# A change to a kernel

A Trainium2 kernel in raw Bass. Each change is traced through the code before it is run; then its result is given, and at the end why.

## The inputs

From the reference program:

~~~python
D_MODEL = 1024
BATCH = 1
SEQ = 512
DEPTH = 2
N_EVEN = (DEPTH + 1) // 2
N_ODD = DEPTH // 2
GLA_HEADS = 4
GLA_DK = 64
GLA_DV = 128
GLA_GATE_RANK = 16
GLA_GATE_TAU = 16.0
GLA_CHUNK = 64
DSA_HEADS = 4
DSA_HEAD_DIM = 128
IDX_HEADS = 8
IDX_DIM = 64
DSA_TOPK = 256
POOL_WINDOWS = (2, 4, 8, 16)
POOL_GROUPS = 4
POOL_CH = 128
SB_HEADS = 4
SB_HEAD_DIM = 128
BLOCK_Q = 128
ROPE_THETA = 10000.0
NORM_EPS = 1e-6
D_FF = ((8 * D_MODEL + 3 * 256 - 1) // (3 * 256)) * 256
AB_SPLITS = (GLA_HEADS * GLA_DK, GLA_HEADS * GLA_DK, GLA_HEADS * GLA_DV, GLA_GATE_RANK,
             GLA_HEADS * GLA_DV,
             DSA_HEADS * DSA_HEAD_DIM, DSA_HEADS * DSA_HEAD_DIM, DSA_HEADS * DSA_HEAD_DIM,
             IDX_HEADS * IDX_DIM, IDX_DIM, IDX_HEADS)
AB_IN = sum(AB_SPLITS)
D_MIX_AB = GLA_HEADS * GLA_DV + DSA_HEADS * DSA_HEAD_DIM
CD_SPLITS = (POOL_GROUPS * POOL_CH, SB_HEADS * SB_HEAD_DIM, SB_HEADS * SB_HEAD_DIM,
             SB_HEADS * SB_HEAD_DIM)
def setup_inputs(seed=0):
    out = dict(first_inputs(seed))
    for name, value in second_inputs(seed + 1).items():
        if name != "x":
            out[name + "_2"] = value
    for name, value in third_inputs(seed + 2).items():
        if name != "x":
            out[name + "_3"] = value
    return out
def setup_inputs(seed=0):
    import zlib
    import numpy as np
    out = dict(_drawn_inputs(seed))
    spreads = {}
    factors = {'gla_gate_b': 8.0,
     'dsa_q_norm': 3.217,
     'dsa_k_norm': 3.867,
     'ctx_3': 8.0,
     'c_ctx_3': 8.0,
     'b_mod_3': 8.0,
     'g_pre_mix_3': 7.602,
     'g_post_mix_3': 7.729,
     'g_pre_mlp_3': 7.663,
     'g_post_mlp_3': 8.0,
     'ret_decay_logit_3': 8.0,
     'sgu_w_s_3': 3.231,
     'sgu_b_s_3': 8.0,
     'sgu_norm_3': 8.0,
     'w_branch_a_3': 3.412,
     'w_branch_b_3': 3.709}
    for name, (base, spread) in spreads.items():
        noise = np.random.default_rng([zlib.crc32(name.encode()), seed]).standard_normal(out[name].shape)
        drawn = base * np.exp(spread * noise) if base else spread * noise
        out[name] = __import__('jax').numpy.asarray(drawn.astype(out[name].dtype))
    for name, factor in factors.items():
        out[name] = (out[name] * factor).astype(out[name].dtype)
    return out
~~~

## The kernel

This version passes the check below. Parts that the changes do not touch are left out, as marked.

~~~python
from contextlib import ExitStack, contextmanager
import numpy as np
import concourse.bass as bass
from concourse import mybir
F32 = mybir.dt.float32
F32R = mybir.dt.float32r
I32 = mybir.dt.int32
ALU = mybir.AluOpType
ACT = mybir.ActivationFunctionType
AX = mybir.AxisListType
P = 128
S = 512
D = 1024
KD = D // P
# ... lines 15 to 24 left out
RING = 4
SLOT = 8 * P
ADA_RING = 4
POOL = 58
SPLIT_RING = 2
ACT_ROWS = 8
TRIG = (12, 13, 10, 11)
FIRST_ROWS = (0, 2, 4, 6, 8, 14, 16, 18, 20, 22, 24, 26, 28, 34, 36, 38)
# ... lines 33 to 83 left out
def late_constants():
# ... lines 85 to 89 left out
    cols = np.tile(np.arange(64, dtype=np.float32), S // 64)
    freqs = (np.float32(10000.0) ** (-np.arange(32, dtype=np.float32) / 32)).astype(np.float32)
    ang = np.concatenate([rows[:, None] * freqs, cols[:, None] * freqs], axis=-1).astype(np.float64).T
# ... lines 93 to 105 left out
VECTORS = [
    ("mix_norm", 2 * D), ("ffn_norm", 2 * D), ("ada_b", 2 * 6 * D), ("gla_gate_b", 256), ("gla_out_norm", P),
    ("dsa_q_norm", P), ("dsa_k_norm", P), ("pool_scale", 4 * P), ("sb_q_norm", P), ("sb_k_norm", P),
    ("norm_mix_2", 2 * D), ("norm_ffn_2", 2 * D), ("norm_final_2", D), ("m_conv_w_2", 4 * D), ("m_conv_b_2", D),
    ("m_head_norm_2", D), ("c_b_in_2", 2 * D), ("c_dw_w_2", CONV * D), ("c_dw_b_2", D), ("c_ln_g_2", D),
    ("c_ln_b_2", D), ("c_b_out_2", D), ("f_conv_w_2", 2 * 3 * 2 * FF), ("f_conv_b_2", 2 * 2 * FF),
    ("b_mod_3", 6 * D), ("g_pre_mix_3", D), ("g_post_mix_3", D), ("g_pre_mlp_3", D), ("g_post_mlp_3", D),
# ... lines 113 to 118 left out
STAGES = [
    ("iq", "feat", 4, 8), ("ik", "feat", 1, 8), ("dv", "tok", 4, 8), ("gv", "tok", 4, 8), ("gq", "feat", 2, 8),
# ... lines 121 to 148 left out
def projection_keys():
    keys = []
    for name, kind, tiles, _ in STAGES:
        keys += [(name, t) for t in range(tiles)]
        if name == "ik":
            keys += [("iw", t) for t in range(NB)] + [("glow", 0)]
        if name == "mqk":
# ... lines 156 to 162 stand in the diff
    for t in range(1, 10):
        k += [("stat_d", t - 1)] if t <= 8 else []
        k += [("rot_d", t - 2)] if t >= 2 else []
    k += [("kdt", t) for t in range(2)] + [("att", h) for h in range(4)]
    units = [(b, h) for b in range(NB) for h in range(4)]
# ... lines 168 to 172 left out
    k += [("ss", 1), ("bc", 1), ("ss", 2), ("bc", 2)]
    k += [("stat_s", t) for t in range(8)] + [("z", 0, j) for j in range(NB)]
    for slot in range(SB_SLOTS):
# ... lines 176 to 180 left out
    k += [("ss", 3), ("bc", 3), ("ss", 4), ("bc", 4)]
    k += [("acol", 0)]
    for slot in range(10):
# ... lines 184 to 190 left out
    k += [("ss", 5), ("bc", 5), ("ss", 6), ("bc", 6), ("ssc", 0), *(("dw", t) for t in range(KD)), ("lnm", 0), ("lnv", 0), ("ss", 7), ("bc", 7)]
    k += [("ss", 8), ("ss", 9), ("bc", 9), ("bc", 8)]
# ... lines 193 to 198 left out
    k += [("ssy", 0), ("ss", 10), ("bc", 10), ("ssy", 1)]
# ... lines 200 to 226 left out
class Ring:
    def __init__(self, banks, full, empty, keys):
        self.banks, self.full_sem, self.empty_sem = banks, full, empty
        self.number = {key: n for n, key in enumerate(keys)}
# ... lines 231 to 236 left out
    def filled(self, key):
        return self.full_sem, self.number[key] + 1
    def emptied(self, key):
        n = self.number[key]
        return self.empty_sem[n % RING], n // RING + 1
class Chip:
    def __init__(self, nc, ctx, dram):
        self.dram = dram
        def sb(name, shape, dt=F32):
            return ctx.enter_context(nc.sbuf_tensor(name, shape, dt))
        def sem(name):
            return ctx.enter_context(nc.semaphore(name))
# ... lines 249 to 252 left out
        with ExitStack() as rows:
            self.ada = rows.enter_context(nc.sbuf_tensor("ada_ring", [P, (ADA_RING - 1) * D], F32))
            self.cond = rows.enter_context(nc.sbuf_tensor("cond", [P, 2 * D], F32))
        self.late_r = sb("late_rounded", [P, (ADA_RING + 1) * D], F32R)
        self.sq_const = sb("squares", [P, len(SQUARES) * P])
        self.other = sb("others", [P, sum(v.shape[1] for v in other_constants().values())])
        self.vec = sb("vectors", [P, NV])
# ... lines 260 to 263 left out
        self.mod = sb("mod", [P, 4 * 48])
        self.gain = sb("gain", [P, 9 * 8])
        self.acc = sb("ada_acc", [P, 8])
        self.small = sb("small", [P, 208])
# ... lines 268 to 276 left out
        with ExitStack() as mlstm:
            mlstm.enter_context(nc.sbuf_tensor("below_m_lo", [P, (KD + 36) * S], F32))
# ... lines 279 to 285 left out
        self.sgu_w = self.cond[:, 3 * S:4 * S]
        self.sgu_b = self.cond[:, 2 * S:3 * S]
        banks = [ctx.enter_context(nc.psum_tensor(n, [P, RING, S], F32)) for n in ("proj_banks", "mix_banks")]
        self.proj = Ring(banks[0], sem("proj_full"), [sem(f"proj_empty{i}") for i in range(RING)], projection_keys())
        self.mix = Ring(banks[1], sem("mix_full"), [sem(f"mix_empty{i}") for i in range(RING)], mixing_keys())
        self.landed = [sem(f"w_landed{i}") for i in range(RING)]
        self.first_rows = [sem(f"first_row{i}") for i in range(len(FIRST_ROWS))]
        self.ada_landed = [sem(f"ada_landed{i}") for i in range(ADA_RING)]
# ... lines 294 to 300 stand in the diff
            "p_head", "hm_ready", "hsq_ready", "den_abs", "u_ready", "u_centred", "u_sq", "u_normed", "u_act",
            "x_ready", "r_normed", "ctx_sq", "ctx_scaled", "hc_ready", "final_sq", "final_summed", "final_sum", "vs_var", "vs_std", "vs_ready", "lg_abs", "lg_ready", "table_arg", "table_ready",
            "pr_ready", "sgu_ready", "merged", "relu_ready", "mlp_raw", "mlp_hi", "mlp_mid", "y_sq", "y_summed", "out_ready", "out_stored",
        )}
        self.first_chunk, n = {}, 0
        self.first_split, m = {}, 0
        for s in STAGES:
            self.first_chunk[s[0]] = n
# ... lines 309 to 312 left out
    def T(self, i, n=1):
        return self.pool[:, i * S:(i + n) * S]
    def X(self, k):
        return self.x[:, k * S:(k + 1) * S]
    def H(self, k):
        return self.h[:, k * S:(k + 1) * S]
    def ada_slot(self, row):
        q = row % ADA_RING
        if q < ADA_RING - 1:
            return self.ada[:, q * D:(q + 1) * D]
        return self.cond[:, D:2 * D] if row < 80 else self.T(56, 2)
    def ada_has_landed(self, row):
        return self.ada_landed[row % ADA_RING], 16 * (row // ADA_RING + 1)
    def last_mid(self, n, raw=None, rows=None):
        raw, rows = raw or self.relu_raw, rows or self.ada
# ... lines 328 to 332 left out
    def late_tile(self, i):
        src = self.ada if i < 4 else self.cond
        return src[:, (i % 4) * S:(i % 4 + 1) * S]
# ... lines 336 to 357 left out
    def ctx(self, k):
        return self.ada[:, k * CTX:(k + 1) * CTX]
    def q_scale(self, h):
        return self.small[:, 192 + NB * h:192 + NB * (h + 1)]
    def k_scale(self, h):
        return self.small[:, 176 + NB * h:176 + NB * (h + 1)]
    def ctx_square(self, k):
        return self.cond[:, k * CTX:(k + 1) * CTX]
# ... lines 366 to 369 left out
    def m_limit(self, h):
        return self.cond[:, (h % 2) * S:(h % 2 + 1) * S]
    def m_floor(self, h):
        return self.cond[:, (2 + h % 2) * S:(3 + h % 2) * S]
# ... lines 374 to 390 left out
    def const(self, name):
        at = 0
        for k, v in other_constants().items():
            if k == name:
                return self.other[:, at:at + v.shape[1]]
            at += v.shape[1]
        raise KeyError(name)
    def v(self, name, k=0, n=1):
        return self.vec[:, VCOL[name] + k:VCOL[name] + k + n]
    def m(self, layer, part, k=0, n=1):
        at = 48 * layer + 8 * part + k
        return self.mod[:, at:at + n]
    def g(self, use, k=0, n=1):
        return self.gain[:, 8 * use + k:8 * use + k + n]
    def slot(self, chunk):
        i = chunk % RING
        return self.w[:, i * SLOT:(i + 1) * SLOT]
# ... lines 408 to 415 left out
    def link(self, ins):
        self.done(ins, self.chain)
    def done(self, ins, sem):
        ins.then_inc(sem, 1)
        self.eng.wait_ge(sem, self.next(sem))
# ... lines 421 to 425 left out
MODULATED = {0: (0, 0, 0, 1), 1: (1, 0, 3, 2), 2: (2, 1, 0, 3), 3: (3, 1, 3, 4), 9: (4, 2, 0, 6), 10: (5, 2, 3, 7)}
NORM_OF = {stage: r for r, stage in NORM_AFTER.items()}
PLAIN = {4: ("norm_mix_2", 0), 5: ("norm_ffn_2", 0), 6: ("norm_mix_2", 8), 7: ("norm_ffn_2", 8)}
PLAIN_SPLIT = (4, 5, 7)
SQ0, RSTD = 44, 54
def stat_count(norm):
    return norm if norm < 9 else norm - 1
def h_count(norm, k):
# ... lines 434 to 444 stand in the diff
    for stage in STAGES:
        name, kind, tiles, kt = stage
        first, total = c.first_chunk[name], chunks_of(stage)
        if kt == FT:
            split = c.first_split[name]
            with sp.Fori(0, 2) as i:
                for q in range(12):
                    sp.wait_ge(s["w_split"], i * 12 + (split + q - RING + 1))
                    w = pieces(kt)[q % 3] * P
                    src = d["w_" + name][bass.ds(i * 4 + q // 3, 1)].rearrange("o p f -> p (o f)")[:, (q % 3) * SLOT:(q % 3) * SLOT + w]
                    sp.dma_start(c.slot(first + q)[:, 0:w], src).then_inc(c.landed[(first + q) % RING], 16)
            continue
        looped = kind in ("loop", "branch")
# ... lines 458 to 465 stand in the diff
            use0 = proj.number[(name, 0)]
            with sp.Fori(1, total // RING) as i:
                for q in range(RING):
                    if kind == "branch":
                        if q < 3:
                            sp.wait_ge(s["w_split"], 3 * (i - 1) + (c.first_split[name] + q + 1))
                        else:
                            sp.wait_ge(proj.full_sem, 6 * (i - 1) + (use0 + 6))
                    elif name in SPLIT:
                        sp.wait_ge(s["w_split"], RING * (i - 1) + (c.first_split[name] + q + 1))
                    else:
                        sp.wait_ge(proj.full_sem, use0 + (RING // per) * (i - 1) + q // per + 1)
                    sp.dma_start(c.slot(first + q), d["w_" + name][bass.ds(i * RING + q, 1)].rearrange("o p f -> p (o f)")) \
                        .then_inc(c.landed[(first + q) % RING], 16)
    for k in range(KD):
        sp.wait_ge(s["out_ready"], k + 1)
        sp.dma_start(d["out"][k * P:(k + 1) * P, :], c.X(k)).then_inc(s["out_stored"], 16)
    sp.wait_ge(s["out_stored"], 16 * KD)
def chunk_use(c, chunk):
    name = [s[0] for s in STAGES if c.first_chunk[s[0]] <= chunk][-1]
    if name in SPLIT and (name != "br" or (chunk - c.first_chunk[name]) % 4 < 3):
        n = chunk - c.first_chunk[name]
        return c.sem["w_split"], c.first_split[name] + (n if name != "br" else 3 * (n // 4) + n % 4) + 1
    _, kind, tiles, kt = STAGE[name]
    n = chunk - c.first_chunk[name]
# ... lines 491 to 498 left out
def gpsimd_program(nc, pool, c):
    d, s = c.dram, c.sem
    row = lambda ap: ap.partition_broadcast(P)
    pool.dma_start(c.cond[:, 0:D], row(d["c"])).then_inc(s["c_loaded"], 16)
    for dst, src in (
        (c.T(31).bitcast(I32), row(d["positions"])),
        (c.wsmall[:, :], d["w_small"]), (c.gate_up[:, :], d["gla_gate_up"]), (c.m_bias[:, :], d["m_bias"]),
    ):
        pool.dma_start(dst, src).then_inc(s["setup"], 16)
    def modulation(first, count):
        dram = first + len(FIRST_ROWS)
        for q in range(ADA_RING):
            if first > 0:
                pool.wait_ge(s["ada_used"], first + q - ADA_RING + 1)
            pool.dma_start(c.ada_slot(first + q), d["ada"][dram + q]).then_inc(c.ada_landed[q], 16)
        with pool.Fori(1, count // ADA_RING) as i:
            for q in range(ADA_RING):
# ... lines 516 to 523 stand in the diff
    ):
        pool.dma_start(dst, src).then_inc(s["late"], 16)
    pool.wait_ge(s["gla_ready"], 2)
    modulation(32, 48)
    pool.wait_ge(*c.proj.filled(("up0", 2 * FT - 1)))
    pool.dma_start(c.pool_w, d["pool_w"]).then_inc(s["pool_loaded"], 16)
    pool.wait_ge(s["ada_used"], 80)
    pool.dma_start(c.cond[:, 0:D], row(d["c_3"])).then_inc(s["cond_loaded"], 16)
    pool.dma_start(c.cond[:, D:2 * D], row(d["c_ctx_3"])).then_inc(s["cond_loaded"], 16)
    modulation(80, 48)
    pool.wait_ge(s["m_lo_ready"], KD)
    pool.dma_start(c.ada[:, 0:KD * CTX].rearrange("p (k t) -> p k t", k=KD), d["ctx"].rearrange("(k p) t -> p k t", p=P)).then_inc(s["ctx_loaded"], 16)
    pool.wait_ge(*c.proj.filled(("dn2", 7)))
    for t in range(KD):
        for n, k in enumerate(range(CONV - PE_TAPS[t], CONV)):
# ... lines 539 to 542 left out
    pool.wait_ge(*c.mix.filled(("ss", 9)))
# ... lines 544 to 548 left out
def tensor_program(nc, pe, c):
    s, proj, mix, T, H = c.sem, c.proj, c.mix, c.T, c.H
    mm = nc.tensor.matmul
    def open_bank(ring, key):
        pe.wait_ge(*ring.may_fill(key))
        return ring.bank(key)
    def feature_tile(name, t, rhs, n=S, ready=None):
        bank = open_bank(proj, (name, t))
        per = pieces(STAGE[name][3])
        k = 0
        for q, size in enumerate(per):
            chunk = c.first_chunk[name] + t * len(per) + q
            pe.wait_ge(*c.chunk_landed(chunk))
            for i in range(size):
                if ready is not None:
                    pe.wait_ge(*ready(k))
                last = mm(bank[:, 0:n], c.slot(chunk)[:, i * P:(i + 1) * P], rhs(k), start=k == 0, stop=k == sum(per) - 1)
                k += 1
        last.then_inc(proj.full_sem, 1)
    def first_pair(name, r, lo):
        split0 = c.first_split[name]
        keep_clock(open_bank(proj, (name, 0)))
        for k in range(KD):
            pe.wait_ge(s["h_rounded"], 8 * SPLIT_NORMS.index(r) + k + 1)
            w = slice(k * P, (k + 1) * P)
# ... lines 574 to 579 left out
        for t in range(2):
            for k in range(KD):
                pe.wait_ge(s["h_ready"], h_count(r, k))
                last = mm(proj.bank((name, t)), c.hi(split0 + t)[:, k * P:(k + 1) * P], lo(k), start=False, stop=k == KD - 1)
            last.then_inc(proj.full_sem, 1)
    def pair_step(name, k, hi, lo, first=0):
        split0, w = c.first_split[name], slice(k * P, (k + 1) * P)
        for t in range(2):
            bank = open_bank(proj, (name, t)) if k == first else proj.bank((name, t))
            if k == first:
# ... lines 590 to 594 left out
    def split_loop(name, hi, lo, ready, norm=None, started=False):
# ... lines 596 to 598 left out
        def four_tiles(i, first=0):
            for j in range(first, 4):
# ... lines 601 to 603 left out
                for q, size in enumerate(per):
                    n = j * len(per) + q
                    pe.wait_ge(s["w_split"], i * (4 * len(per)) + (split0 + n + 1))
                    for b in range(size):
                        if j == 0 and ready is not None and ready(k) is not None:
                            pe.wait_ge(*ready(k))
# ... lines 610 to 625 left out
        bank, n = open_bank(proj, (name, t)), c.first_split[name] + t
# ... lines 627 to 650 left out
    def token_tiles(name, part, lhs, toks=4, between=None):
        for q in range(4):
            chunk = c.first_chunk[name] + 4 * part + q
# ... lines 654 to 664 left out
    def sum_squares(key, ready, tile, count, n=S, first=0, end=None):
        bank = open_bank(mix, key) if first == 0 else mix.bank(key)
        for k in range(first, end or count):
            pe.wait_ge(*ready(k))
            last = mm(bank[:, 0:n], c.square("ones"), tile(k), start=k == 0, stop=k == count - 1)
        if end is None:
# ... lines 671 to 677 left out
    def norm(r):
        n = stat_count(r)
        if r > 0:
            keep_clock(open_bank(mix, ("ss", r)))
# ... lines 682 to 690 left out
        if r > 0:
            keep_clock(open_bank(mix, ("bc", r)))
        pe.wait_ge(s["rstd_ready"], r + 1)
        spread_rows(r, 1)
    def row_sums(r, squares, first, last):
        bank = (open_bank(mix, ("ss", r)) if first else mix.bank(("ss", r)))[0:4, 0:P]
        for j in range(NB):
            ins = mm(bank, c.const("pick")[:, 4 * j:4 * j + 4], squares[:, j * P:(j + 1) * P], start=first and j == 0,
# ... lines 699 to 701 left out
    def spread_rows(r, at):
        bank = open_bank(mix, ("bc", r))
        for j in range(NB):
            last = mm(bank[:, j * P:(j + 1) * P], c.const("sel")[0:4, j * P:(j + 1) * P], T(RSTD)[0:4, at * P:(at + 1) * P], start=True, stop=True)
        last.then_inc(mix.full_sem, 1)
    def swap(key, name, src):
        mm(open_bank(mix, key), c.square(name), src, start=True, stop=True).then_inc(mix.full_sem, 1)
    def h_ready(r):
        return lambda k: (s["h_ready"], h_count(r, k))
    def h_tok(k, t):
        return c.h[:, k * S + t * P:k * S + (t + 1) * P]
# ... lines 713 to 724 stand in the diff
                bank = open_bank(proj, ("iw", n))
                for k in range(KD):
                    last = mm(bank[:, 0:8], h_tok(k, n), c.wsmall[:, 32 * k + 16:32 * k + 24], start=k == 0, stop=k == 7)
                last.then_inc(proj.full_sem, 1)
            bank = open_bank(proj, ("glow", 0))
            for k in range(KD):
                last = mm(bank[0:16, :], c.wsmall[:, 32 * k:32 * k + 16], H(k), start=k == 0, stop=k == 7)
            last.then_inc(proj.full_sem, 1)
    def value_half(n):
        q, half = n // 2, n % 2
        chunk = c.first_chunk["dv"] + q
        pe.wait_ge(*c.chunk_landed(chunk))
        for t in range(2 * half, 2 * half + 2):
# ... lines 738 to 742 left out
    pe.wait_ge(s["iq_ready"], 5)
# ... lines 744 to 757 left out
    for name in ("gq", "gk"):
        for t in range(STAGE[name][2]):
            feature_tile(name, t, H)
    def gla_transpose(t):
        if t == 0:
            pe.wait_ge(s["gla_ready"], 2)
        bank = open_bank(mix, ("kdt", t))
# ... lines 765 to 767 left out
    def gla_scores(h):
        bank, r = open_bank(mix, ("att", h)), 64 * (h % 2)
        for n in range(NB):
            w = slice(n * P, (n + 1) * P)
# ... lines 772 to 775 left out
        bank = open_bank(mix, ("kv", t, e))
# ... lines 777 to 782 left out
    def gla_values(h):
# ... lines 784 to 786 left out
        bank = open_bank(mix, ("o", h))
        for n in range(NB):
            w = slice(n * P, (n + 1) * P)
# ... lines 790 to 797 left out
        bank = proj.bank(("gr", t)) if half else open_bank(proj, ("gr", t))
# ... lines 799 to 830 left out
    for t in range(10):
# ... lines 832 to 842 left out
        if 2 <= t <= 5:
            pe.wait_ge(s["head_normed"], t - 1)
# ... lines 845 to 858 left out
    pe.wait_ge(s["head_roped"], 8)
# ... lines 860 to 898 left out
    def stick_scores(h):
        pe.wait_ge(s["head_normed"], 4 + h + 1)
# ... lines 901 to 904 left out
    def stick_sums(h):
        pe.wait_ge(s["sp_ready"], h + 1)
        sp = T(34 + 3 * (h % 2), 3)
# ... lines 908 to 919 left out
        bank = open_bank(mix, ("sb", h))
# ... lines 921 to 930 left out
        if slot in SB_SCORES:
            stick_scores(SB_SCORES[slot])
        if slot in SB_SUMS:
            stick_sums(SB_SUMS[slot])
        if slot in SB_VALUES:
# ... lines 936 to 944 left out
        bank, squares = open_bank(mix, ("stat_s", t - 1)), T(20 + (t - 1) % 2)
# ... lines 946 to 972 left out
        bank = open_bank(proj, key)
# ... lines 974 to 978 left out
    bank = open_bank(mix, ("acol", 0))
    for j in range(NB):
        last = nc.tensor.transpose(bank[:, 4 * j:4 * j + 4], T(29)[0:4, j * P:(j + 1) * P], c.square("ident")[0:4, 0:4])
# ... lines 982 to 1039 left out
        bank = open_bank(mix, ("dw", t - 1))
# ... lines 1041 to 1073 left out
    for t in range(9):
        if t < 8:
            if t == 0:
                pe.wait_ge(s["h_ready"], h_count(9, KD - 1))
# ... lines 1078 to 1082 left out
    pe.wait_ge(s["head_roped"], 16)
# ... lines 1084 to 1118 left out
        bank = open_bank(mix, ("four", t))
# ... lines 1120 to 1124 left out
        bank = open_bank(mix, ("sgu", t))
# ... lines 1126 to 1135 left out
    with pe.Fori(0, 4) as i:
        for j in range(12):
# ... lines 1138 to 1151 left out
            at = (0, 4, 6)[g - 3]
            for k, src in enumerate(srcs):
                last = mm(proj.banks[:, u % RING, :], c.slot(ch)[:, (at + k) * P:(at + k + 1) * P], src,
# ... lines 1155 to 1161 left out
    sum_squares(("ssy", 1), lambda k: (s["y_summed"], KD - 2) if k == 0 else proj.emptied(("dnr", KD - 1)), lambda k: H((4, y_square(KD - 1))[k]), 2)
ATT = (16, 20, 21, 9)
TRI = (0, 512, 896, 1152, 1280)
RP = (24, 25, 26, 53, 54, 55)
MIXED_M = 12
def scalar_program(nc, act, c):
    s, proj, mix, T, H, X = c.sem, c.proj, c.mix, c.T, c.H, c.X
    st = Steps(act, s["act_chain"])
    def f(out, in_, func, **kw):
        return nc.scalar.activation(out, in_, func, **kw)
    def copy_out(ring, key, dst, func=ACT.Copy, rows=P, n=S, **kw):
        act.wait_ge(*ring.filled(key))
        st.last(f(dst, ring.bank(key)[0:rows, 0:n], func, **kw), ring.emptied(key))
    eps = c.const("eps")
    def root(key, dst, count, n=S):
        copy_out(mix, key, dst, ACT.Sqrt, n=n, scale=1.0 / count, bias=eps)
    def round_h(r, k):
        act.wait_ge(s["h_raw"], 8 * PLAIN_SPLIT.index(r) + k + 1)
        st.done(f(c.norm_hi(r, k), H(k), ACT.Copy), s["h_rounded"])
    def round_chunk(name, n):
        split, chunk = c.first_split[name] + n, c.first_chunk[name] + n
# ... lines 1183 to 1189 left out
    def round_ahead(name, i, j):
        split, chunk = c.first_split[name] + j + SPLIT_RING, c.first_chunk[name] + j + SPLIT_RING
        act.wait_ge(c.landed[chunk % RING], i * 16 + 16 * (chunk // RING + 1))
        st_round(f(c.hi(split), c.slot(chunk), ACT.Copy))
    def round_down(layer):
        for n in range(SPLIT_RING, 3 * KD):
# ... lines 1196 to 1202 left out
            if layer == 3 and n >= 3 * KD - KD:
                k = n - 3 * KD + KD
                act.wait_ge(s["ctx_scaled"], k + 1)
                st.done(f(c.ctx(k), c.ctx(k), ACT.Identity, scale=c.g(6, k), bias=c.m(3, 0, k)), s["hc_ready"])
# ... lines 1207 to 1212 left out
            if k == KD - 1:
                prepare(NORM_OF[name])
            square(NORM_OF[name], k)
    def set_table(func):
# ... lines 1217 to 1223 stand in the diff
            act.wait_ge(s["x_ready"], KD + k + 1)
        st.done(f(T(SQ0 + k), X(k), ACT.Square), s["sq_ready"])
        if r == 8:
            st.done(f(H(k), X(k), ACT.Square, scale=c.v("norm_final_2", k)), s["final_sq"])
# ... lines 1228 to 1231 left out
    def norm(r):
# ... lines 1233 to 1235 left out
                    prepare(r)
                square(r, k)
        act.wait_ge(*mix.filled(("ss", r)))
        ins = f(T(RSTD)[0:4, 0:P], mix.bank(("ss", r))[0:4, 0:P], ACT.Sqrt, scale=1.0 / D, bias=eps[0:4, :])
# ... lines 1240 to 1246 stand in the diff
                round_h(r, k)
    def final_norms():
        act.wait_ge(s["final_sum"], 1)
        both = T(RSTD)[0:4, 2 * P:3 * P]
        f(both, both, ACT.Sqrt, scale=1.0 / D, bias=c.const("eps_squared")[0:4, :]).then_inc(s["final_sum"], 1)
        f(T(RSTD)[0:4, 0:P], mix.bank(("ss", 8))[0:4, 0:P], ACT.Sqrt, scale=1.0 / D, bias=eps[0:4, :]).then_inc(mix.emptied(("ss", 8))[0], 1)
        shift_and_round(9)
    def shift_and_round(r):
        use, layer, part, ready = MODULATED[r]
        act.wait_ge(s["mod_ready"], ready)
        for k in range(KD):
            act.wait_ge(s["xn_ready"], 8 * list(MODULATED).index(r) + k + 1)
            if r in SPLIT_NORMS:
                st.done(f(c.norm_hi(r, k), H(k), ACT.Identity, bias=c.m(layer, part, k)), s["h_rounded"])
            else:
                f(H(k), H(k), ACT.Identity, bias=c.m(layer, part, k)).then_inc(s["h_ready"], 1)
    def head_stat(ring, key, raw, sq, scale=1.0):
# ... lines 1264 to 1270 stand in the diff
    act.wait_ge(s["constants"], 16 * 2)
    norm(0)
# ... lines 1273 to 1282 stand in the diff
        copy_out(proj, ("iw", n), c.small[:, 8 + 8 * n:16 + 8 * n], n=8, scale=(8 ** -0.5) * (64 ** -0.5))
    copy_out(proj, ("glow", 0), T(53)[0:16, :], rows=16)
    n = 0
    for b in range(1, NB):
        for h in range(8):
            if n >= 2:
                act.wait_ge(s["idx_used"], n - 1)
            copy_out(mix, ("idx", b, h), T(20 + n % 2)[:, 0:P * (b + 1)], ACT.Relu, n=P * (b + 1))
            n += 1
    for t in range(4):
        copy_out(proj, ("dv", t), T(34 + t))
    for t in range(2):
        act.wait_ge(*mix.filled(("gate", t)))
        f(T(54 + t), mix.bank(("gate", t)), ACT.Identity, bias=c.v("gla_gate_b", t))
        st.last(f(T(56 + t), mix.bank(("gate", t)), ACT.Abs, bias=c.v("gla_gate_b", t)), mix.emptied(("gate", t)))
    st.link(f(T(56, 2), T(56, 2), ACT.Exp, scale=-1.0))
    st.done(f(T(56, 2), T(56, 2), ACT.Ln, bias=c.const("one")), s["gate_ready"])
    for t in range(4):
        copy_out(proj, ("gv", t), T(30 + t))
    for t in range(2):
        copy_out(proj, ("gq", t), T(26 + t), scale=64 ** -0.5)
    for t in range(2):
        copy_out(proj, ("gk", t), T(28 + t))
    for n in range(2, 4):
        trig(n)
    for t in range(2):
        act.wait_ge(s["span_ready"], t + 1)
# ... lines 1310 to 1313 left out
        last = T(56 + t).rearrange("p (n c) -> p n c", c=CHUNK)[:, :, CHUNK - 1:CHUNK]
        st.done(f(c.small[:, 40 + 8 * t:48 + 8 * t].unsqueeze(2), last, ACT.Exp, scale=1 / 16), s["decay_ready"])
    for t in range(9):
        if 2 <= t < 4:
            act.wait_ge(s["head_normed"], t - 1)
# ... lines 1319 to 1326 left out
    for t in range(2):
        copy_out(mix, ("kdt", t), T(14 + t))
# ... lines 1329 to 1331 left out
    def gla_evict(key):
# ... lines 1333 to 1335 left out
        if kind == "stat_o":
            copy_out(mix, ("stat_o", 0), T(52)[:, 0:P], ACT.Sqrt, n=P, scale=1.0 / P, bias=eps)
        if kind == "gr" and key[2] == 1:
            copy_out(proj, ("gr", t), T(22 + t))
    units = [(b, h) for b in range(NB) for h in range(4)]
    for n in range(len(units) + 2):
        if n < 16:
# ... lines 1343 to 1345 left out
            st.done(f(z, z, ACT.Exp, scale=c.q_scale(h)[:, b:b + 1], bias=c.small[:, 56 + n % 2:57 + n % 2],
                      accum_out=c.small[:, 58 + n % 2:59 + n % 2]), s["p_ready"])
# ... lines 1348 to 1386 left out
    for t in range(9):
        if t < 8:
            if 2 <= t < 4:
                act.wait_ge(s["head_normed"], 4 + t - 1)
# ... lines 1391 to 1409 left out
        st.link(f(l, l, ACT.Exp, scale=-1.0))
        st.done(f(l, l, ACT.Ln, bias=c.const("one")), s["z_ready"])
# ... lines 1412 to 1418 left out
    for slot in range(SB_SLOTS):
# ... lines 1420 to 1426 left out
        if slot in SB_SCORES:
            softplus_parts(SB_SCORES[slot])
        if slot in SB_SUMS:
            stick_weights(SB_SUMS[slot])
        if slot in SB_VALUES:
# ... lines 1432 to 1467 left out
    def round_head(h):
        for k in range(2):
            act.wait_ge(s["mixed"], 4 + 2 * h + k + 1)
            f(c.mout_hi(2 * h + k), H(2 * h + k), ACT.Copy).then_inc(s["m_hi"], 1)
    for slot in range(12):
# ... lines 1473 to 1542 left out
    for k in range(KD):
        act.wait_ge(s["u_normed"], k + 1)
        st.done(f(H(k), T(11 + k), ACT.Silu, scale=c.v("c_ln_g_2", k), bias=c.v("c_ln_b_2", k)), s["u_act"])
        f(c.cout_hi(k), H(k), ACT.Copy).then_inc(s["u_hi"], 1)
# ... lines 1547 to 1563 left out
    for t in range(8):
        if t >= 2:
            act.wait_ge(s["head_roped"], 8 + t - 1)
# ... lines 1567 to 1573 left out
        for n, (at, width) in enumerate(TABLES):
# ... lines 1575 to 1607 left out
    def gate_tiles(i, last=False):
# ... lines 1609 to 1624 left out
    gate_tiles(3, last=True)
# ... lines 1626 to 1636 left out
    def relu_tiles(i, last=False):
# ... lines 1638 to 1646 left out
    for k in range(KD):
# ... lines 1648 to 1653 left out
        f(H(y_square(k)), c.late_tile(k), ACT.Square).then_inc(proj.emptied(("dnr", k))[0], 1)
# ... lines 1655 to 1674 left out
TAPS_BEFORE = [sum(PE_TAPS[:t]) for t in range(KD + 1)]
PAD = S + CONV - 1
def diagonal(c, t, n):
    at = (TAPS_BEFORE[t] + n) * P
# ... lines 1679 to 1684 left out
def vector_program(nc, dve, c):
    s, proj, mix, T, H, X, small = c.sem, c.proj, c.mix, c.T, c.H, c.X, c.small
    st = Steps(dve, s["dve_chain"])
    v = nc.vector
    def tt(out, a, b, op):
        return v.tensor_tensor(out, a, b, op)
# ... lines 1691 to 1696 left out
    def ada_row(row, cond, column):
        dve.wait_ge(*c.ada_has_landed(row))
        w = c.ada_slot(row)
        v.tensor_tensor_reduce(w, w, cond, 1.0, 0.0, ALU.mult, ALU.add, column).then_inc(s["ada_used"], 1)
# ... lines 1701 to 1705 left out
    def add_bias(layer, first, n, bias, at):
        cols = c.mod[:, 48 * layer + first:48 * layer + first + n]
        st.link(tt(cols, cols, c.v(bias, at + first, n), ALU.add))
# ... lines 1709 to 1720 left out
    def inverse_root(r):
        dve.wait_ge(*mix.emptied(("ss", r)))
        st.done(v.reciprocal(T(RSTD)[0:4, P:2 * P], T(RSTD)[0:4, 0:P]), s["rstd_ready"])
# ... lines 1724 to 1734 left out
    def scale_tiles(r):
        dve.wait_ge(*mix.filled(("bc", r)))
        rstd = mix.bank(("bc", r))
        for k in range(KD):
            if r in MODULATED:
                st.done(stt(H(k), X(k), c.g(MODULATED[r][0], k), rstd, ALU.mult, ALU.mult), s["xn_ready"])
            else:
                name, at = PLAIN[r]
                ins = stt(H(k), X(k), c.v(name, at + k), rstd, ALU.mult, ALU.mult)
                if r in SPLIT_NORMS:
                    st.done(ins, s["h_raw"])
                else:
                    ins.then_inc(s["h_ready"], 1)
                    dve.wait_ge(s["h_ready"], h_count(r, k))
        dve.sem_inc(*mix_release(mix, ("bc", r)))
        if r in SPLIT_NORMS:
            for k in range(KD):
                dve.wait_ge(s["h_rounded"], 8 * SPLIT_NORMS.index(r) + k + 1)
                hi = c.norm_hi(r, k).bitcast(F32)
                if r in MODULATED:
                    use, layer, part, _ = MODULATED[r]
                    ins = stt(c.norm_lo(r, k), H(k), c.m(layer, part, k), hi, ALU.add, ALU.subtract)
                else:
                    ins = tt(c.norm_lo(r, k), H(k), hi, ALU.subtract)
                ins.then_inc(s["h_ready"], 1)
                dve.wait_ge(s["h_ready"], h_count(r, k))
    def rest_chunk(name, n):
        split, chunk = c.first_split[name] + n, c.first_chunk[name] + n
# ... lines 1763 to 1765 left out
    def rest_ahead(name, i, j):
        split, chunk = c.first_split[name] + j + SPLIT_RING, c.first_chunk[name] + j + SPLIT_RING
# ... lines 1768 to 1775 left out
    def residual(stage, gate=None, bias=None, after=None):
        r = [r for r in NORM_AFTER if NORM_AFTER[r] == stage][0]
        for k in range(KD):
# ... lines 1779 to 1787 left out
            elif bias is not None:
                ins = stt(X(k), proj.bank(key), bias(k), X(k), ALU.add, ALU.add)
# ... lines 1790 to 1796 left out
    def rotation_table(n):
# ... lines 1798 to 1800 left out
        st.link(ts(T(42), T(41), 1 / (2 * np.pi), ALU.mult, phase / (2 * np.pi), ALU.add))
        st.link(ts(T(42), T(42), ROUND, ALU.add, ROUND, ALU.subtract))
        st.link(stt(out, T(42), -TURN[0], T(41), ALU.mult, ALU.add))
        st.link(stt(out, T(42), -TURN[1], out, ALU.mult, ALU.add))
        st.link(stt(out, T(42), -TURN[2], out, ALU.mult, ALU.add))
# ... lines 1806 to 1821 stand in the diff
        rotation_table(n)
    dve.wait_ge(s["trig_ready"], 2)
    st.link(ts(T(13), T(13), c.const("sign_i"), ALU.mult))
    def rotate(key, dst, src, cos, sin, tmp, sem):
        dve.wait_ge(*mix.filled(key))
        st.last(tt(tmp, mix.bank(key), sin, ALU.mult), mix.emptied(key))
        st.link(tt(dst, src, cos, ALU.mult))
        st.done(tt(dst, dst, tmp, ALU.add), sem)
    for t in range(5):
        rotate(("rot_i", t), T(t), T(5 + t), T(12), T(13), T(31), s["iq_ready"])
# ... lines 1832 to 1834 left out
    for b in range(1, NB):
# ... lines 1836 to 1838 left out
        for h in range(8):
            rel, w = T(20 + n % 2), small[:, 8 + 8 * b + h:9 + 8 * b + h]
            dve.wait_ge(*mix.emptied(("idx", b, h)))
            if h == 0:
                st.link(ts(score[:, 0:P * b], rel[:, 0:P * b], w, ALU.mult))
                st.done(stt(score[:, P * b:width], rel[:, P * b:width], w, c.square("causal_neg"), ALU.mult, ALU.add), s["idx_used"])
            else:
                st.done(stt(score[:, 0:width], rel[:, 0:width], w, score[:, 0:width], ALU.mult, ALU.add), s["idx_used"])
            n += 1
    top8 = small[:, 120:128]
# ... lines 1849 to 1858 left out
    dve.wait_ge(s["gate_ready"], 1)
    for t in range(2):
# ... lines 1861 to 1866 left out
        st.done(tt(g.rearrange("p (n c) -> p n c", c=CHUNK), bn[:, :, CHUNK - 1:CHUNK].broadcast_to([P, NCH, CHUNK]),
                   bn, ALU.subtract), s["span_ready"])
# ... lines 1869 to 1871 left out
    for t in range(2):
        dve.wait_ge(s["decay_ready"], t + 1)
# ... lines 1874 to 1877 left out
        st.done(tt(T(26 + t), T(26 + t), e[3], ALU.mult), s["gla_ready"])
# ... lines 1879 to 1972 left out
    def ada_in_loop(i, q, layer, ctx):
# ... lines 1974 to 1981 left out
        v.tensor_tensor_reduce(w, w, c.cond[:, 0:D], 1.0, 0.0, ALU.mult, ALU.add, c.acc[:, q:q + 1]).then_inc(s["ada_used"], 1)
        dve.wait_ge(s["ada_used"], i * 4 + row + 1)
    def ada_columns(i, layer, ctx):
        done = 11 * (layer - 1)
        for n in range(2 if ctx else 1):
            to = 48 * layer if n == 0 else 3 * 48
            v.tensor_copy(c.mod[:, bass.ds(i * 4 + to, 4)], c.acc[:, 4 * n:4 * n + 4]).then_inc(s["ada_copied"], 1)
# ... lines 1989 to 2037 left out
    def pooled(g):
        dve.wait_ge(*proj.emptied(("cu", g)))
        src = T(g)
        for n in range(g + 1):
            sh, dst = 2 ** n, T(4 + n % 2)
            st.link(tt(dst[:, sh:S], src[:, sh:S], src[:, 0:S - sh], ALU.add))
            st.link(v.tensor_copy(dst[:, 0:sh], src[:, 0:sh]))
            src = dst
# ... lines 2046 to 2062 left out
    def softplus(h):
        z, sp = T(28 + 3 * (h % 2), 3)[:, 0:TRI[4]], T(34 + 3 * (h % 2), 3)[:, 0:TRI[4]]
# ... lines 2065 to 2083 left out
    for slot in range(SB_SLOTS):
        if slot < 8:
            rest_s(8 + slot + SPLIT_RING)
        if slot in SB_SUMS:
            stick_left(SB_SUMS[slot])
        if slot in SB_SOFT:
            softplus(SB_SOFT[slot])
        if slot in SB_VALUES:
# ... lines 2092 to 2108 left out
        bank = proj.bank(("mqk", t))
# ... lines 2110 to 2171 left out
    for slot in range(12):
# ... lines 2173 to 2283 left out
    def final_norms():
        both = T(RSTD)[0:4, 2 * P:3 * P]
        dve.wait_ge(*mix.filled(("ss", 9)))
        st.link(ts(both, mix.bank(("ss", 8))[0:4, 0:P], EPS, ALU.mult))
        tt(both, both, mix.bank(("ss", 9))[0:4, 0:P], ALU.add).then_inc(s["final_sum"], 1)
        dve.wait_ge(s["final_sum"], 2)
        dve.sem_inc(*mix_release(mix, ("ss", 9)))
        st.done(v.reciprocal(T(RSTD)[0:4, 3 * P:4 * P], both), s["rstd_ready"])
        dve.wait_ge(*mix.emptied(("ss", 8)))
        st.done(v.reciprocal(T(RSTD)[0:4, P:2 * P], T(RSTD)[0:4, 0:P]), s["rstd_ready"])
        scale_tiles(9)
        dve.wait_ge(*mix.filled(("bc", 8)))
        for k in range(KD):
            st.done(stt(X(k), X(k), c.v("norm_final_2", k), mix.bank(("bc", 8)), ALU.mult, ALU.mult), s["x_ready"])
        dve.sem_inc(*mix_release(mix, ("bc", 8)))
# ... lines 2299 to 2308 left out
    own, before, after = (T(at, 2)[:, 0:width] for at, width in TABLES)
# ... lines 2310 to 2352 left out
    for t in range(2):
        key = ("sgu", t)
        dve.wait_ge(*mix.filled(key))
        for g in range(2):
            r = slice(64 * g, 64 * g + 64)
            bias = c.sgu_b[r, (2 * t + g) * P:(2 * t + g + 1) * P].unsqueeze(1).broadcast_to([64, NB, P])
# ... lines 2359 to 2366 left out
    def branch_tiles(i, last=False):
        for n in range(2):
# ... lines 2369 to 2377 left out
            for g in range(3):
# ... lines 2379 to 2381 left out
                dst = out if g == 0 else T(30)
                tt(dst, proj.banks[:, u % RING, :], T(24 + 3 * n + g), ALU.mult).then_inc(proj.empty_sem[u % RING], 1)
# ... lines 2384 to 2394 left out
    branch_tiles(3, last=True)
    def post_norm(stage, r, y, at, gain, sem):
# ... lines 2397 to 2400 left out
        for k in range(KD):
            st.link(stt(y(at + k), y(at + k), c.g(gain, k), T(RSTD), ALU.mult, ALU.mult))
            st.done(tt(X(k), X(k), y(at + k), ALU.add), sem)
# ... lines 2404 to 2406 left out
    def square_tiles(i, last=False):
        for j in range(4):
# ... lines 2409 to 2416 left out
            at = i * (4 * S)
# ... lines 2418 to 2475 left out
def lay_out(a):
# ... lines 2477 to 2502 left out
    small = np.concatenate([ab[:, 1024:1040], ab[:, 3664:3672], mw[:, 3072:3080]], 1)
# ... lines 2504 to 2531 left out
~~~

## The check

Each version is built for the chip and then run in the instruction-level simulator with its race detector on. The run must end, and the outputs must be finite and agree with the reference within bounds. A version can fail by a data race, a semaphore race, a deadlock, NaN or inf, wrong values, a read of memory that it has not written, or a refusal by the build. The simulator fills memory that was never written with NaN and refuses most reads of bytes that still belong to an earlier tile.

## Change 1, to the kernel above

~~~diff
--- before.py
+++ after.py
@@ -156,7 +156,7 @@
             keys += [("mi", 0), ("mf", 0)]
     return keys
 def mixing_keys():
-    k = [("ss", 0), ("bc", 0)]
+    k = [("ss", 0), ("bc", 0), ("shifts", 0)]
     k += [("rot_i", t) for t in range(5)]
     k += [("idx", b, h) for b in range(1, NB) for h in range(8)]
     k += [("gate", t) for t in range(2)]
@@ -294,7 +294,7 @@
         self.sem = {n: sem(n) for n in (
             "x_loaded", "c_loaded", "constants", "squares_in", "setup", "late", "pool_loaded", "dft_loaded", "cond_loaded", "ctx_loaded", "late_tables", "act_chain", "dve_chain",
             "sq_summed", "rstd_ready", "cond_ready", "pos_ready", "trig_ready", "ada_used", "ada_copied", "ada_first", "mod_ready", "sq_ready", "xn_ready", "h_ready",
-            "iq_ready", "idx_used", "gate_ready", "span_ready", "decay_ready", "gla_ready", "head_normed", "head_roped",
+            "x_rest_loaded", "shift_ready", "iq_ready", "idx_used", "gate_ready", "span_ready", "decay_ready", "gla_ready", "head_normed", "head_roped",
             "state_ready", "gla_var", "gr_ready", "mixed", "max_ready", "p_ready", "pn_ready",
             "gla_hi", "gla_lo", "dsa_hi", "pool_hi", "sb_hi", "m_hi", "m_lo_ready", "u_hi", "u_lo", "merged_hi", "merged_lo", "pooled", "z_ready", "k_scaled", "sp_ready", "lw_ready", "w_ready", "wneg_ready",
             "diag_ready", "convolved", "conv_init", "conv_act", "mid_raw", "mid_rounded", "mid_ready", "w_rounded", "w_split", "w_used", "h_raw", "h_rounded", "m_gate", "m_rows", "m_guard", "e_arg", "e_ready",
@@ -434,11 +434,12 @@
     return 8 * (norm if norm < 8 else norm - 1) + k + 1
 def sync_program(nc, sp, c):
     d, s = c.dram, c.sem
-    for dst, src in ((c.other, d["others"]), (c.vec, d["vectors"])):
-        sp.dma_start(dst[:, :], src).then_inc(s["constants"], 16)
-    sp.dma_start(c.x[:, :].rearrange("p (k t) -> p k t", k=KD), d["x"].rearrange("(k p) t -> p k t", p=P)).then_inc(s["x_loaded"], 16)
-    for r in range(ACT_ROWS, len(FIRST_ROWS)):
-        sp.dma_start(c.T(FIRST_ROWS[r], 2), d["ada"][r]).then_inc(c.first_rows[r], 16)
+    sp.dma_start(c.other[:, :], d["others"]).then_inc(s["constants"], 16)
+    for half in range(2):
+        k = slice(half * KD // 2, (half + 1) * KD // 2)
+        sp.dma_start(c.x[:, :].rearrange("p (k t) -> p k t", k=KD)[:, k, :], d["x"].rearrange("(k p) t -> p k t", p=P)[:, k, :]) \
+            .then_inc(s[("x_loaded", "x_rest_loaded")[half]], 16)
+    sp.dma_start(c.vec[:, :], d["vectors"]).then_inc(s["constants"], 16)
     proj = c.proj
     def load(stage, n, chunk):
         sp.dma_start(c.slot(chunk), d["w_" + stage][n]).then_inc(c.landed[chunk % RING], 16)
@@ -458,8 +459,13 @@
         for n in range(RING if looped else total):
             if first + n >= RING:
                 sp.wait_ge(*chunk_use(c, first + n - RING))
+            if RING <= first + n < RING + 3:
+                sp.wait_ge(*c.mix.filled(("shifts", 0)))
             load(name, n, first + n)
             if first + n == 1:
+                for r in range(ACT_ROWS):
+                    sp.dma_start(c.T(FIRST_ROWS[r], 2), d["ada"][r]).then_inc(c.first_rows[r], 16)
+            if first + n == 3:
                 sp.dma_start(c.sq_const[:, :], d["squares"]).then_inc(s["squares_in"], 16)
         if looped:
             per = len(pieces(kt))
@@ -516,8 +522,8 @@
                 pool.wait_ge(s["ada_used"], i * ADA_RING + (first + q - ADA_RING + 1))
                 pool.dma_start(c.ada_slot(first + q), d["ada"][bass.ds(i * ADA_RING + (dram + q), 1)].rearrange("o p f -> p (o f)")) \
                     .then_inc(c.ada_landed[q], 16)
+    pool.wait_ge(c.first_rows[-1], 16)
     pool.wait_ge(c.first_rows[ACT_ROWS - 1], 16)
-    pool.wait_ge(c.first_rows[-1], 16)
     modulation(0, 32)
     for dst, src in (
         (c.sgu_norm[:, :], row(d["sgu_norm"])), (c.small[:, 0:8], row(d["decay"])),
@@ -713,12 +719,20 @@
     pe.wait_ge(s["constants"], 16 * 2)
     norm(0)
     pe.wait_ge(s["squares_in"], 16)
-    for t in range(6):
-        if t < 5:
-            feature_tile(*(("iq", t) if t < 4 else ("ik", 0)), H, ready=h_ready(0))
-        if t >= 1:
-            pe.wait_ge(*proj.emptied(("iq", t - 1) if t < 5 else ("ik", 0)))
-            swap(("rot_i", t - 1), "swap32", T(5 + t - 1))
+    for t in range(3):
+        feature_tile("iq", t, H, ready=(lambda k: (s["xn_ready"], k + 1)) if t == 0 else None)
+    pe.wait_ge(s["shift_ready"], 1)
+    bank = open_bank(mix, ("shifts", 0))
+    for t in range(3):
+        for k in range(KD):
+            last = mm(bank[:, t:t + 1], c.slot(c.first_chunk["iq"] + t)[:, k * P:(k + 1) * P], c.m(0, 0, k), start=k == 0, stop=k == KD - 1)
+    last.then_inc(mix.full_sem, 1)
+    feature_tile("iq", 3, H, ready=h_ready(0))
+    for t in range(1, 6):
+        if t == 4:
+            feature_tile("ik", 0, H)
+        pe.wait_ge(*proj.emptied(("iq", t - 1) if t < 5 else ("ik", 0)))
+        swap(("rot_i", t - 1), "swap32", T(5 + t - 1))
         if t == 4:
             pe.wait_ge(s["setup"], 16 * 4)
             for n in range(NB):
@@ -1217,7 +1231,7 @@
         st.link(f(c.small[:, 160:161], eps, func))
     def square(r, k):
         if r == 0:
-            act.wait_ge(s["x_loaded"], 16)
+            act.wait_ge(s["x_loaded" if k < KD // 2 else "x_rest_loaded"], 16)
         elif r in NORM_AFTER:
             act.wait_ge(*proj.emptied((NORM_AFTER[r], k)))
         else:
@@ -1240,7 +1254,7 @@
         ins.then_inc(mix.emptied(("ss", r))[0], 1)
         if r in SPLIT_UP:
             round_chunk(SPLIT_UP[r], 1)
-        if r in MODULATED:
+        if r in MODULATED and r > 0:
             shift_and_round(r)
         elif r in SPLIT_NORMS:
             for k in range(KD):
@@ -1264,7 +1278,7 @@
         act.wait_ge(*ring.filled(key))
         f(raw, ring.bank(key), ACT.Copy, scale=scale)
         st.last(f(sq, ring.bank(key), ACT.Square), ring.emptied(key))
-    for r in range(ACT_ROWS):
+    for r in range(ACT_ROWS, len(FIRST_ROWS)):
         act.dma_start(T(FIRST_ROWS[r], 2), c.dram["ada"][r]).then_inc(c.first_rows[r], 16)
     act.wait_ge(s["c_loaded"], 16)
     st.done(f(c.cond[:, 0:D], c.cond[:, 0:D], ACT.Silu), s["cond_ready"])
@@ -1273,10 +1287,18 @@
     def trig(n):
         act.wait_ge(s["pos_ready"], n + 1)
         st.done(f(T(TRIG[n]), T(TRIG[n]), ACT.Sin), s["trig_ready"])
+    act.wait_ge(s["shift_ready"], 1)
+    act.wait_ge(*proj.filled(("iq", 2)))
+    for k in range(KD):
+        f(H(k), H(k), ACT.Identity, bias=c.m(0, 0, k)).then_inc(s["h_ready"], 1)
+    shifts = c.small[:, 176:179]
+    copy_out(mix, ("shifts", 0), shifts, n=3)
+    act.wait_ge(s["setup"], 16 * 4)
+    for t in range(3):
+        copy_out(proj, ("iq", t), T(5 + t), ACT.Identity, bias=shifts[:, t:t + 1])
     for n in range(2):
         trig(n)
-    act.wait_ge(s["setup"], 16 * 4)
-    for t in range(5):
+    for t in range(3, 5):
         key = ("iq", t) if t < 4 else ("ik", 0)
         copy_out(proj, key, T(5 + t))
     for n in range(NB):
@@ -1806,16 +1828,21 @@
         if phase:
             st.link(ts(out, out, phase, ALU.add))
         st.done(ts(out, out, 3.1415925, ALU.min, -3.1415925, ALU.max), s["pos_ready"])
+    def first_rows(first, end):
+        for r in range(first, end):
+            dve.wait_ge(c.first_rows[r], 16)
+            at = FIRST_ROWS[r]
+            st.link(v.tensor_tensor_reduce(T(at, 2), T(at, 2), c.cond[:, 0:D], 1.0, 0.0, ALU.mult, ALU.add, c.mod[:, r:r + 1]))
     dve.wait_ge(s["cond_ready"], 1)
-    for r, at in enumerate(FIRST_ROWS):
-        if r == len(FIRST_ROWS) - 2:
-            inverse_root(0)
-        dve.wait_ge(c.first_rows[r], 16)
-        st.link(v.tensor_tensor_reduce(T(at, 2), T(at, 2), c.cond[:, 0:D], 1.0, 0.0, ALU.mult, ALU.add, c.mod[:, r:r + 1]))
+    first_rows(ACT_ROWS, len(FIRST_ROWS))
     dve.wait_ge(s["constants"], 16 * 2)
-    add_bias(0, 0, 16, "ada_b", 0)
+    add_bias(0, 8, 8, "ada_b", 0)
     gains(0, 0, 1, "mix_norm", 0)
+    inverse_root(0)
     norm(0)
+    first_rows(0, ACT_ROWS)
+    cols = c.mod[:, 0:8]
+    st.done(tt(cols, cols, c.v("ada_b", 0, 8), ALU.add), s["shift_ready"])
     dve.wait_ge(s["setup"], 16 * 4)
     st.link(v.tensor_copy(T(40), T(31).bitcast(I32)))
     for n in range(2):
~~~

### Trace

1. Hunks in order.
- `mixing_keys`: `("shifts", 0)` becomes mix number 2, and every later key moves up one.
- Semaphores: `x_rest_loaded` and `shift_ready` are added.
- sync head: `others`, two halves of x, `vectors`; the ada row loads leave this place.
- sync loop: chunks 4 to 6 also wait for the shifts fill; ada rows 0–7 follow chunk 1; `squares` follows chunk 3.
- gpsimd: two row waits swap places.
- tensor: iq 0–2 run on unshifted H, then the shifts columns, iq 3, and a regrouped swap loop.
- scalar: `square` picks its semaphore by k; `norm(0)` skips the shift; ACT loads rows 8–15; new shift code; iq 0–2 take a bias from `small[:, 176:179]`.
- vector: rows 8–15, gains, `inverse_root(0)`, `norm(0)`, then rows 0–7 and `shift_ready`.

2. Mix ring. With RING = 4: ss0 is number 0 (bank 0), bc0 1, shifts 2, rot_i0 3, rot_i1 4 (bank 0), rot_i3 6 (bank 2). PE fills in that order: `norm(0)`, shifts, then swaps. Shifts is emptied once by `copy_out(mix, ("shifts", 0), shifts, n=3)`, so rot_i3 can open bank 2. The printed users find their bank by key, so the displacement carries through.

3. x halves. Slices are 0:4 and 4:8. ACT squares k = 0..3 behind `x_loaded` and 4..7 behind `x_rest_loaded`, 16 each, one DMA per semaphore. DVE reads X(4..7) in `scale_tiles(0)`; does it know they landed? `inverse_root` waits `mix.emptied(("ss", 0))`, which ACT raises after all eight squares were waited on and summed. It does. `constants` still totals 32, and the waits printed on it ask for 32.

4. Ada rows. FIRST_ROWS indices 0–7 are T 0,2,4,6,8,14,16,18 and 8–15 are T 20,22,24,26,28,34,36,38. ACT loads the latter, sync the former; all 16 semaphores get one DMA. The sync loads sit after chunk 1, where `first + n >= RING` is false, so nothing blocks them. Position data in T(31) and the squares in T(44..51) do not overlap.

5. DVE values. Row r fills `mod[:, r]`, so rows 8–15 give part 1, the scale. `add_bias(0, 8, 8, "ada_b", 0)` touches mod 8..15 with bias columns 8..15, and `gains(0, 0, 1, ...)` reads part 1. After `norm(0)`, rows 0–7 give mod 0..7, and `tt(cols, cols, c.v("ada_b", 0, 8), ALU.add)` completes them before `shift_ready` becomes 1. Each reduction goes through `st.link`. Vectors are present because `constants` 32 was waited on earlier. The body of `gains` is left out, but its call is unchanged.

6. PE start. `feature_tile("iq", 0, ...)` waits `xn_ready` at k + 1; `scale_tiles` raises it once per tile through `st.done`. iq 1 and 2 follow on the same queue. The old loop took H after the shift; now H(k) = X·g·rstd here. Then ACT rewrites H in place: can it overtake the matmuls? It waits `proj.filled(("iq", 2))`, full_sem ≥ 3, on the last matmul of iq 2; the Trainium skill's TensorE page says MATMULs complete in program order. The removed ACT wait on `xn_ready` is covered through PE, and the one on `mod_ready` is replaced by `shift_ready`, since ACT reads only mod 0..7, which are complete only at `shift_ready`.

7. Shifts columns. Output is `bank[:, t:t+1]`, [128, 1] fp32; stationary is the tile of chunk t, moving is `c.m(0, 0, k)`, [128, 1] from SBUF. Three groups share one bank, each with `start` at k = 0. Does the second erase the first? They run one after another, all eight steps complete before the next start; the skill's PSUM page says that flag clears bits, not data, and the columns are disjoint. `spread_rows` uses the same form, four starts in one bank.

8. Weight slots. Chunks 0–2 must survive until the shifts matmuls. Chunks 4, 5, 6 reuse slots 0, 1, 2. Guard: `RING <= first + n < RING + 3` covers exactly 4, 5, 6, waiting mix full_sem ≥ 3, raised by the final shifts matmul. Chunk 7 uses slot 3, whose iq 3 use is waited on by `chunk_use`. No overwrite.

9. Arithmetic. Wᵀ(xn + shift) = Wᵀxn + Wᵀshift. Output features lie on partitions, so column t is a per-partition constant added over tokens: `ACT.Identity, bias=shifts[:, t:t + 1]`. iq 3, ik, iw and glow use the shifted H: iq 3 waits `h_ready(0)`, which ACT raises eight times, the same total as before. Later `h_count` values hold.

10. Bias read after write on ACT. `copy_out` writes `small[:, 176:179]`, then iq 0 reads it. Does `st.last` wait? Its body is left out, yet the gate code writes T(56+t) through `st.last` and the next instruction reads T(56, 2), and `st.last` is handed the semaphore with its count. The printed use depends on it waiting. Columns 176..191 are `k_scale`, whose writers are left out; that use belongs to the later head work, past the iq chain.

11. T(5..7) written by ACT. Rows 2 and 3 lived in T(4..7) and DVE reduced them in place. ACT waits `shift_ready`, after all eight reductions, and `setup` 64 still precedes the first copy. T(12), T(13) hold no row.

12. Cycles. sync blocks at chunk 4 on shifts; shifts needs `shift_ready`, hence rows 0–7 (issued after chunk 1) and DVE `norm(0)`, hence bc0, hence `inverse_root`, ACT and x. PE also needs `squares_in`, issued after chunk 3. None lies behind chunk 4. ACT: `shift_ready`, iq 2 filled, shifts filled, then iq 0–2, all before its trig waits. DVE then waits `setup`, raises `pos_ready` twice, waits `trig_ready` 2. ACT continues with iq 3 and ik.

13. Swap loop. t = 1..3 swap rot_i0..2 after iq 0..2 are emptied; t = 4 runs ik (proj number 4, bank 0, iq 0 already emptied), swap 3, iw and glow; t = 5 swaps ik. All five rot_i keys appear once and in order. iq 3 emptied needs trig, which needs DVE only up to `pos_ready`, so no cycle.

14. gpsimd. Both row semaphores still reach 16; the ada slots are not FIRST_ROWS space, so the swap only changes timing. Two extra semaphores leave the printed total under the 256 on the core, of which some are reserved.

15. Weighing. The riskiest access is the second read of weight chunks 0–2, closed by `sp.wait_ge(*c.mix.filled(("shifts", 0)))`; next is H rewritten in place, closed by `proj.filled(("iq", 2))`. No fault is found. A residual risk sits in left-out lines around `small[:, 176:179]` and the DVE `norm`. The forecast is a pass.

Verdict before the run: it passes the check (chance of passing: 85 in 100).

### Result

The version passed the check. It also gave the right result on a Trainium2 chip.

## Why change 1 passed

A near version deadlocked:

~~~text
DeadlockException: Deadlock detected!
simulate(): machine quiescent with 13 timeline(s) still parked — deadlock:
  Core 0: DVE waits for PE, PE waits for DVE.
  The program has branches, so an instruction said to be still to come may never run.
  Core 0: DVE is stuck at I-12617 (TensorScalarPtr, kernel.py:1718): mix_full (Sem105) is 1 and must be >= 2. PE I-1635 (Matmult, kernel.py:711) would add 1, but comes 4 instructions after I-1631, where PE is stuck; 285 more instructions would add to it.
[cut]
~~~

From that version to this one:

~~~diff
--- before.py
+++ after.py
@@ -1839,4 +1839,5 @@
     add_bias(0, 8, 8, "ada_b", 0)
     gains(0, 0, 1, "mix_norm", 0)
+    inverse_root(0)
     norm(0)
     first_rows(0, ACT_ROWS)
~~~

The place easiest to break is the DVE start. The old loop called `inverse_root(0)` at `r == len(FIRST_ROWS) - 2`; the diff deletes that loop, so the call has to return ahead of `norm(0)`. It does: `inverse_root(0)` stands after `gains(0, 0, 1, "mix_norm", 0)`.

It matters because its reciprocal raises `rstd_ready`, and PE's `norm` waits `pe.wait_ge(s["rstd_ready"], r + 1)`, that is 1, before `spread_rows` fills `("bc", 0)`. That key is mix number 1, so its fill makes `mix_full` 2, which DVE's `scale_tiles` awaits.

The near version lacks only that line. Its message has DVE needing `mix_full` ≥ 2 at value 1, where `("ss", 0)` alone has filled. PE is stuck at I-1631, four instructions before I-1635, the matmul that would add 1. `spread_rows` issues four matmuls and the last increments, so I-1631 is likely the `rstd_ready` wait; the message does not name that semaphore.

The rule comes from the code: an increment that a partner engine waits for must be issued before its own engine blocks on an answer that the partner gives only behind that wait. The body of DVE's `norm` is left out; the message shows it does not supply the reciprocal for norm 0. The run on the chip is a separate result, and also right.

The trace in hindsight. Step 12 decided it, with the chain DVE `norm(0)`, "hence bc0, hence inverse_root, ACT and x"; step 3 had used the same call to order the X reads. Step 15 ranked the weight slots and the H rewrite as riskiest and did not single out the relocated `inverse_root(0)`, the line the near run shows to be indispensable.

Recounted: shifts is mix number 2 and fills at 3; chunks 4 to 6 reuse slots 0 to 2; `k_scale` spans columns 176 to 191. Step 10 rested on the left-out body of `st.last`, step 5 on that of `gains`. The pass settles, for this version, the open doubts on `small[:, 176:179]` and the DVE `norm`.

To carry over. When a rewrite deletes a loop that carried a call raising another engine's semaphore, check that the call still comes before its own engine's wait on that other engine's answer.
